# A change to a kernel

A Trainium2 kernel in raw Bass. Each change is traced through the code before it is run; then its result is given, and at the end why.

## The inputs

From the reference program:

~~~python
D_MODEL = 1024
BATCH = 1
SEQ = 256
DEPTH = 2
CHUNK = 64
D_MIX = D_MODEL
D_LRU = D_MIX // 2
LRU_BLOCKS = 8
LRU_BLOCK = D_LRU // LRU_BLOCKS
CONV_WIDTH = 4
LRU_C = 8.0
D_ATTN = D_MIX - D_LRU
HEAD_DIM = 64
N_Q_HEADS = D_ATTN // HEAD_DIM
N_KV_HEADS = 2
Q_PER_KV = N_Q_HEADS // N_KV_HEADS
D_KV = N_KV_HEADS * HEAD_DIM
WINDOW = 128
WINDOW_CHUNKS = WINDOW // CHUNK
BAND = WINDOW_CHUNKS * CHUNK
ROT_DIM = HEAD_DIM // 4
ROPE_THETA = 500000.0
MASK_VALUE = -1e30
OFF_GATE = D_LRU
OFF_Q = 2 * D_LRU
OFF_K = OFF_Q + D_ATTN
OFF_V = OFF_K + D_KV
D_IN = OFF_V + D_KV
D_FF = 2816
N_EXPERTS = 8
TOP_K = 2
D_FF_EXPERT = 2816
MOE_BLOCK = 256
N_DENSE = (DEPTH + 1) // 2
N_MOE = DEPTH // 2
DEEPNORM_ALPHA = (2 * DEPTH) ** 0.25
DEEPNORM_BETA = (8 * DEPTH) ** -0.25
LN_EPS = 1e-5
kernel_name = 'hybrid_rglru_swa_moe_deepnorm'
F32 = jnp.float32
~~~

The reference program's inputs, by name, type and shape:

~~~text
x: float32 [1, 256, 1024]
ln1_g: float32 [2, 1024]
ln1_b: float32 [2, 1024]
w_in: float32 [2, 1024, 1792]
conv_w: float32 [2, 4, 512]
conv_b: float32 [2, 512]
lru_wa: float32 [2, 8, 64, 64]
lru_ba: float32 [2, 512]
lru_wx: float32 [2, 8, 64, 64]
lru_bx: float32 [2, 512]
lru_lambda: float32 [2, 512]
attn_sink: float32 [2, 8]
w_out: float32 [2, 1024, 1024]
ln2_g: float32 [2, 1024]
ln2_b: float32 [2, 1024]
ffn_w_gate: float32 [1, 1024, 2816]
ffn_w_up: float32 [1, 1024, 2816]
ffn_w_down: float32 [1, 2816, 1024]
router_w: float32 [1, 1024, 8]
router_b: float32 [1, 8]
exp_w_gate: float32 [1, 8, 1024, 2816]
exp_w_up: float32 [1, 8, 1024, 2816]
exp_w_down: float32 [1, 8, 2816, 1024]
~~~

## The kernel

This version passes the check below. Parts that the changes do not touch are left out, as marked.

~~~python
from contextlib import ExitStack
import numpy as np
import concourse.bass as bass
from concourse import mybir
F32 = mybir.dt.float32
F32R = mybir.dt.float32r
I32 = mybir.dt.int32
U32 = mybir.dt.uint32
ALU = mybir.AluOpType
ACT = mybir.ActivationFunctionType
AX = mybir.AxisListType.X
P = 128
T = 256
NT = T // P
D = 1024
KT = D // P
DEPTH = 2
# ... lines 18 to 20 left out
HD = 64
# ... lines 22 to 27 left out
NCH = F // FC
NE = 8
ALPHA = float((2 * DEPTH) ** 0.25)
EPS = 1e-5
BIG = 1.0e6
PW = 2048
# ... lines 34 to 36 left out
SLOTS = RAW + 1
SEQ = [*range(RING, RAW), *range(RING), RAW]
SPLIT = 3
HW = PW // 2
MIXP = 11
FFP = 3 * NCH
STREAM = 2 * MIXP + FFP
# ... lines 44 to 58 left out
GATHER_AFTER = {17: 0, 20: 1}
# ... lines 60 to 78 left out
FIRST_GATHER_AFTER = {25: 0, 28: 1}
NTAB = NJ + EXTRA + 1
def piece_of(m):
    J, i = divmod(m, FFP)
    return CLASSES[J], J // 2, i
def home(J, i):
    if isinstance(J, int):
        r, at = divmod(J * FFP + i, SLOTS)
# ... lines 87 to 90 left out
    return s, J * (16 * FFP // RING) + 16 * (STREAM // RING + loads - NJ * FFP // RING + i // RING + 1)
def place(p):
    if p < STREAM:
        return p % RING, 16 * (p // RING + 1)
    return home(0, p - STREAM)
# ... lines 96 to 101 stand in the diff
    def __init__(self, eng, sem):
        self.eng, self.sem, self.base, self.k = eng, sem, 0, 0
    def link(self, ins):
        self.mark(ins)
        self.settle()
    def mark(self, ins):
        self.k += 1
        ins.then_inc(self.sem, 1)
    def settle(self):
        self.eng.wait_ge(self.sem, self.base + self.k)
def build(nc, W, x_d, par_d, wbd_d, gb_d, cst_d, rt_d, out_d):
    with ExitStack() as ctx:
        def sb(name, shape, dt=F32):
            return ctx.enter_context(nc.sbuf_tensor(name, shape, dt))
        def sem(name):
            return ctx.enter_context(nc.semaphore(name))
        raw, low = [], []
        for s in range(RAW):
            with nc.sbuf_tensor(f"raw{s}", [P, PW], F32) as raw_piece:
                raw.append(raw_piece)
            low.append(sb(f"low{s}", [P, PW], F32R))
        whi = sb("whi", [P, SPLIT, PW], F32R)
        with nc.sbuf_tensor("x", [P, NT, D], F32) as x:
            pass
        xl = sb("xl", [P, NT, D], F32R)
        with nc.sbuf_tensor("ah", [P, KT * T], F32R) as ah:
            pass
        xgh = sb("xgh", [P, KT, P], F32R)
        xg = sb("xg", [P, KT, 2 * NARROW])
        with nc.sbuf_tensor("al", [P, KT * T], F32R) as al:
            pass
        xgl = sb("xgl", [P, KT, P], F32R)
# ... lines 134 to 137 left out
        ident = sb("ident", [P, P])
# ... lines 139 to 141 left out
        sm = sb("sm", [P, 5, 16])
        bnst = sb("bnst", [P, NT, 2, 6])
        mv = sb("mv", [P, NT, 2])
        rstd = sb("rstd", [P, NT])
        eps = sb("eps", [P, 1])
        extra_i = sb("extra_i", [P, 1], I32)
        jobs_i = sb("jobs_i", [P, NTAB], I32)
# ... lines 149 to 156 stand in the diff
        yh = sb("yh", [P, D], F32R)
        with nc.sbuf_tensor("yl", [P, D], F32R) as yl:
            pass
        xr = sb("xr", [P, D])
        with nc.sbuf_tensor("xT", [P, KT, T], F32) as xT:
            pass
        xh = sb("xh", [P, NT, D], F32R)
        tabs = sb("tabs", [P, 688])
        acc = sb("acc", [P, NT, D])
        with nc.sbuf_tensor("spare", [P, PW], F32) as spare:
# ... lines 167 to 171 left out
        def region(first, n, pat=None, **kw):
# ... lines 173 to 185 left out
        gb = region(6160, 2048, pat="p (a n) -> p a n", a=2)
# ... lines 187 to 192 left out
        hs = region(0, NT * FC, pat="p (t n) -> p t n", t=NT)
        tri = rtab[:, 0:P]
# ... lines 195 to 201 stand in the diff
        lg = small(0, 16, "p (t e) -> p t e", t=NT)
        mx8 = small(16, 16, "p (t e) -> p t e", t=NT)
# ... lines 204 to 216 left out
        def tab(first, n=NE):
# ... lines 218 to 222 left out
        off, part, ej = (tab(80 + 20 * i, NTAB) for i in range(3))
# ... lines 224 to 230 left out
        bank = ctx.enter_context(nc.psum_tensor("bank", [P, 8, 512], F32))
# ... lines 232 to 235 left out
        def low_of(p):
            return low_slot(place(p)[0])
# ... lines 238 to 242 left out
        used = sem("piece_used")
# ... lines 244 to 247 left out
        wbd_in = sem("wbd_in")
        gb_in = sem("gb_in")
# ... lines 250 to 255 stand in the diff
        u_sb = sem("u_sb")
        uc_rdy = sem("uc_rdy")
# ... lines 258 to 271 left out
        yl_rdy = sem("yl_rdy")
        s_ps = sem("s_ps")
# ... lines 274 to 280 stand in the diff
        hTh0_rdy = sem("hTh_rdy_last_chunk_tile0")
        hTl0_rdy = sem("hTl_rdy_last_chunk_tile0")
        eps_rdy = sem("eps_rdy")
        xTa_rdy = sem("xTa_rdy")
        xTb_rdy = sem("xTb_rdy")
        yh_sb = sem("yh_sb")
        acc0_rdy = sem("acc0_rdy")
# ... lines 288 to 297 left out
        var_rdy = sem("var_rdy")
        std_rdy = sem("std_rdy")
# ... lines 300 to 328 left out
        xgh_rdy = sem("xgh_rdy")
        xgl_rdy = sem("xgl_rdy")
# ... lines 331 to 341 left out
        def xbank(t, g):
            return 6 * t + g
        @block.sync
        def _(sp):
# ... lines 346 to 352 left out
            with sp.Fori(1, rounds) as r:
                for s in range(RING):
                    sp.wait_ge(used, r * (2 * RING) + 2 * (s + 1 - RING))
                    sp.dma_start(raw[s][:, :], W[bass.ds(r * RING + s, 1)].rearrange("a p n -> (a p) n")
                                 ).then_inc(raw_in[s], 16)
            for m in range(NJ * FFP):
                s = SEQ[m % SLOTS]
                if FREE <= m < RAW:
                    sp.wait_ge(used, 2 * (STREAM + m - RAW + 1))
                elif m == RAW:
                    sp.wait_ge(o_ps, 2 * DEPTH)
                elif m >= SLOTS:
                    kind, n, i = piece_of(m - SLOTS)
                    if kind == "W":
                        sp.wait_ge(used, 2 * (STREAM + n * FFP + i + 1))
# ... lines 368 to 398 left out
        def _(pool):
# ... lines 400 to 402 left out
            def low(p):
                for h in range(2):
                    pool.wait_ge(hi_rdy, 2 * p + h + 1)
                    nc.gpsimd.tensor_tensor(low_of(p)[:, h * HW:(h + 1) * HW], piece_slot(place(p)[0])[:, h * HW:(h + 1) * HW],
                                            whi[:, p % SPLIT, h * HW:(h + 1) * HW].bitcast(F32),
                                            ALU.subtract).then_inc(pool_lo, 1)
# ... lines 409 to 484 left out
            for l in range(DEPTH):
                if l:
                    pool.wait_ge(x_rdy, 4 * l * NT)
                pool.dma_start(scr[:, 0:1024], wbd_d[l]).then_inc(wbd_in, 16)
                if l == DEPTH - 1:
                    pool.wait_ge(ylru_rdy, 2 * DEPTH)
                    pool.dma_start(rtab[:], rt_d).then_inc(rt_in, 16)
                pool.wait_ge(pt_ps, 4 * (l + 1))
# ... lines 493 to 498 stand in the diff
                    low(POOL_PIECES[1])
                else:
                    job_tables()
                    pool.wait_ge(freed, LAST_SPARE + (NJ // 2 - 1) * FFP + 1)
                    pool.dma_start(gbx.rearrange("p a n -> p (a n)"), gb_d[3]).then_inc(gb_in, 16)
                    pool.wait_ge(gb_in, 16 * 4)
# ... lines 505 to 509 left out
        def _(pe):
            def piece(p, h=1):
                if p in POOL_PIECES:
                    pe.wait_ge(pool_lo, 2 * POOL_PIECES.index(p) + h + 1)
                else:
                    pe.wait_ge(lo_rdy, 2 * p + h + 1)
            def transpose_x(ph, t, groups=(0, 1)):
                for g in groups:
                    if ph == 0:
                        pe.wait_ge(x_in[t], 16)
                        pe.wait_ge(ident_in, 16)
                    else:
                        pe.wait_ge(x_rdy, 2 * (NT * (ph - 1) + t) + g + 1)
                    for k in range(4):
# ... lines 524 to 529 stand in the diff
                    nc.tensor.matmul(bank[:, b, :], src[:, 0:P], src, start=True, stop=True)
            def split_ready(ph, t, g):
                pe.wait_ge(xTl_rdy, 4 * ph + 2 * t + g + 1)
            def three(out, sh, sl, mh, ml, first, last):
                nc.tensor.matmul(out, sh, mh, start=first, stop=False, skip_group_check=True)
                nc.tensor.matmul(out, sh, ml, start=False, stop=False, skip_group_check=True)
                return nc.tensor.matmul(out, sl, mh, start=False, stop=last, skip_group_check=True)
            def mixer(l):
# ... lines 538 to 542 left out
                def channels(p, b):
                    piece(p)
                    wh, wl = wslot(p)
                    for c in range(2):
                        for k in range(KT):
                            last = three(bank[:, b, c * T:(c + 1) * T], wh[:, k, c * P:(c + 1) * P],
                                         wl[:, k, c * P:(c + 1) * P], xTh[:, k, :], xTl[:, k, :], k == 0, k == KT - 1)
                            if c and k % 4 == 3:
                                last.then_inc(used, 1)
                def queries(half, t, ks=range(4)):
                    p = p0 + half
                    for k in ks:
# ... lines 555 to 559 left out
                        if t == NT - 1 and k % 2:
                            last.then_inc(used, 1)
                def rows(p, b, t):
                    wh, wl = wslot(p)
                    for k in range(KT):
# ... lines 565 to 568 left out
                        if t == NT - 1 and k % 4 == 3:
                            last.then_inc(used, 1)
                def gates(cp):
                    pe.wait_ge(wbd_in, 16 * (l + 1))
                    pe.wait_ge(uc_rdy, CT * l + 2 * cp + 2)
                    for g in range(2):
                        b = cp if g == 0 else 7 - cp
                        for c in range(2):
                            last = nc.tensor.matmul(bank[:, b, c * T:(c + 1) * T], wbd[:, g, 2 * cp + c, :],
                                                    uc[:, 2 * cp + c, :], start=True, stop=True)
                        last.then_inc(gate_ps, 1)
                if l == 0:
                    pe.wait_ge(warm_rdy, 1)
# ... lines 582 to 589 stand in the diff
                    queries(0, 0, range(2, 4))
                    queries(0, 1)
# ... lines 592 to 604 left out
                def heads(j):
                    return lambda t, k: (xTh[:, 2 * j + k, t * P:(t + 1) * P], xTl[:, 2 * j + k, t * P:(t + 1) * P])
# ... lines 607 to 656 left out
                def second(k, t, ns=(0, 1)):
                    piece(p0 + 8, k)
                    last = downmm((p0 + 8) % SPLIT, low_of(p0 + 8), k, heads(1)(t, k), False, False, t, ns)
                    if t == NT - 1 and 1 in ns:
                        last.then_inc(used, 1)
# ... lines 662 to 687 left out
                second(1, 1, (1,))
                for t in range(NT):
# ... lines 690 to 696 stand in the diff
                    last = downmm(p % SPLIT, low_of(p), k, act_t(t, k), first and k == 0, last_piece and k == 1, t)
# ... lines 698 to 704 stand in the diff
                wl = wlow[:, k * HW:(k + 1) * HW]
                for n in ns:
                    nc.tensor.matmul(bank[:, 2 + 2 * t + n, :], sh, wh[:, n * 512:(n + 1) * 512], start=st, stop=False,
                                     skip_group_check=True)
                for n in ns:
                    nc.tensor.matmul(bank[:, 2 + 2 * t + n, :], sh, wl[:, n * 512:(n + 1) * 512], start=False,
                                     stop=False, skip_group_check=True)
                for n in ns:
                    last = nc.tensor.matmul(bank[:, 2 + 2 * t + n, :], sl, wh[:, n * 512:(n + 1) * 512], start=False,
                                            stop=en, skip_group_check=True)
                return last
            def gate_up(slot, wlow, half, k, th, tl, t, b):
                wh = whi[:, slot, k * 512:(k + 1) * 512]
                wl = wlow[:, k * 512:(k + 1) * 512]
# ... lines 719 to 724 stand in the diff
                        last = nc.tensor.transpose(bank[:, 6 + t, k * P:(k + 1) * P], src(t, k), ident[:])
                last.then_inc(hT_ps, 1)
            def dense():
                def gate_up_tile(i, half, t):
                    for k in range(4):
# ... lines 730 to 739 left out
                        if t == NT - 1 and k % 2:
                            last.then_inc(used, 1)
# ... lines 742 to 753 left out
                for i, (kind, c) in enumerate(FFORDER[:T_MID]):
                    if i < 2:
                        continue
                    for t in range(NT):
                        if kind == "D":
                            if t == 0:
                                pe.wait_ge(hTl_rdy, c + 1)
                                if c == 0:
# ... lines 762 to 768 stand in the diff
                            gate_up_tile(i, "AB".index(kind), t)
                    if i in T_AFTER:
                        turn_h(T_AFTER[i])
                def part(c):
                    hh, hl = hbuf[c % 2]
                    return lambda t, k: (hh[:, t, k * P:(k + 1) * P], hl[:, t, k * P:(k + 1) * P])
                def half(p, k, c, t):
                    piece(p, k)
                    last = downmm(p % SPLIT, low_of(p), k, part(c)(t, k), False, c == NCH - 1 and k == 1, t)
                    if t == NT - 1:
                        last.then_inc(used, 1)
                def turn_last(t):
                    pe.wait_ge(h_rdy, NT * (NCH - 1) + t + 1)
                    for k in range(2):
                        last = nc.tensor.transpose(bank[:, 6 + t, k * P:(k + 1) * P], hs[:, t, k * P:(k + 1) * P],
                                                   ident[:])
# ... lines 785 to 787 left out
                turn_last(0)
                half(p, 0, NCH - 2, 0)
# ... lines 790 to 800 stand in the diff
                    for t in range(NT):
                        last = nc.tensor.matmul(bank[:, 4 + b, k * P:(k + 1) * P], x[:, t, kk * P:(kk + 1) * P],
# ... lines 803 to 824 left out
            def scatter_narrow(t):
                for n in range(2):
                    r = slice(n * NARROW, (n + 1) * NARROW)
                    nc.tensor.matmul(bank[:, 4 + n, :], ST[r, t, :], yh[r, 0:512], start=True, stop=False,
                                     skip_group_check=True)
                for n in range(2):
                    r = slice(n * NARROW, (n + 1) * NARROW)
                    nc.tensor.matmul(bank[:, 4 + n, :], ST[r, t, :], yl[r, 0:512], start=False, stop=True,
                                     skip_group_check=True).then_inc(sc_ps, 1)
            def narrow_piece(kind, c, slot, h, at):
                w = piece_slot(slot)
                for k in (2 * h, 2 * h + 1):
                    if kind == "D":
                        n = k % 2
                        last = nc.tensor.matmul(bank[n * NARROW:(n + 1) * NARROW, 2, :],
# ... lines 840 to 842 left out
                                                skip_group_check=True)
# ... lines 844 to 846 left out
                    for n in range(2):
                        last = nc.tensor.matmul(
                            bank[n * NARROW:(n + 1) * NARROW, c % 2, 0:FC].rearrange("p (a n) -> p a n", a=2),
                            xg[:, kk, at:at + NARROW], gu[:, :, n * P:(n + 1) * P], start=kk == 0, stop=kk == KT - 1,
                            skip_group_check=True)
                return last
            def between(i, J, wide, wide_before, first):
# ... lines 854 to 875 left out
                halves = FIRST_GATHER_AFTER if first else GATHER_AFTER
# ... lines 877 to 884 left out
            def wide_job(J, n, first):
# ... lines 886 to 888 left out
                for i, (kind, c) in enumerate(FFORDER):
                    slot = (STREAM + n * FFP + i) % SPLIT
                    wl = low_slot(home(J, i)[0])
                    for h in range(2):
                        pe.wait_ge(lo_rdy, 2 * (STREAM + n * FFP + i) + h + 1)
                        if kind == "D":
                            if h == 0:
                                if c == 0:
                                    if first:
                                        pe.wait_ge(cnt_rdy, 1)
                                    else:
                                        pe.wait_ge(yl_sb, J)
                                pe.wait_ge(hTl_rdy, NCH + n * NCH + c + 1)
# ... lines 902 to 907 stand in the diff
                                last = gate_up(slot, wl, "AB".index(kind), k, xgh, xgl, 0, c % 2)
                        last.then_inc(used, 1)
# ... lines 910 to 914 left out
            def narrow_job(J, n, wide_before, event, at):
# ... lines 916 to 926 left out
                for i, (kind, c) in enumerate(FFORDER):
                    slot, there = home(J, i)
                    pe.wait_ge(raw_in[slot], there)
# ... lines 930 to 943 left out
                    between(i, J, False, wide_before, False)
# ... lines 945 to 965 stand in the diff
                pe.wait_ge(mk_rdy, 1)
# ... lines 967 to 974 left out
            mixer(1)
# ... lines 976 to 981 stand in the diff
                    extra = pe.value_load(extra_i[0:1, 0:1], min_val=0, max_val=EXTRA)
# ... lines 983 to 1001 left out
        def _(act):
            act.dma_start(ident[:], cst_d[:, 0:P]).then_inc(ident_in, 16)
            def hi_half(p, h):
# ... lines 1005 to 1008 left out
                if p >= SPLIT:
                    act.wait_ge(used, 2 * (p - SPLIT) + h + 1)
# ... lines 1011 to 1015 left out
            def split_x(ph, t, groups=(0, 1)):
                for g in groups:
                    act.wait_ge(xT_ps, 4 * ph + 2 * t + g + 1)
# ... lines 1019 to 1021 left out
            def std(ph, then_hi):
                for t in range(NT):
                    act.wait_ge(var_rdy, NT * ph + t + 1)
                    if ph == 0:
                        act.wait_ge(eps_rdy, 1)
                    nc.scalar.activation(rstd[:, t:t + 1], mv[:, t, 1:2], ACT.Sqrt, bias=eps[:, 0:1]).then_inc(std_rdy, 1)
                    if t == 0 and then_hi:
# ... lines 1029 to 1040 stand in the diff
                    split_x(0, 0, (0,))
                    hi_half(0, 0)
# ... lines 1043 to 1047 left out
                    nc.scalar.activation(nsp[:, 2], nsp[:, 1], ACT.Exp, scale=-1.0).then_inc(nsp_e, 1)
                hi(p0 + 2)
                def rows_out(j, b, o):
                    act.wait_ge(used, 2 * (p0 + j + 1))
# ... lines 1052 to 1065 left out
                act.wait_ge(used, 2 * (p0 + 2))
# ... lines 1067 to 1069 left out
                for j in range(2):
                    act.wait_ge(used, 2 * (p0 + j + 3))
# ... lines 1072 to 1079 left out
                for g in range(2):
                    for c in (2 * g, 2 * g + 1):
                        nc.scalar.activation(avec[:, c, :], ri[:, 0, c, :], ACT.Exp, scale=nsp[:, 0, l, c:c + 1])
                    for c in (2 * g, 2 * g + 1):
                        last = nc.scalar.activation(tmp[:, c, :], ri[:, 0, c, :], ACT.Tanh,
                                                    scale=nsp[:, 1, l, c:c + 1])
                    last.then_inc(at_rdy, 1)
                nc.scalar.activation(junk[:, 7 + l:8 + l], ident[:, 0:1], ACT.Sqrt)
                def gelu(j):
                    act.wait_ge(used, 2 * (p0 + 6 + j))
# ... lines 1090 to 1108 left out
                for b in range(4):
                    act.wait_ge(s_max, 5 * l + b + 1)
                    for r in range(4):
                        n = 4 * b + r
                        last = nc.scalar.activation(pr[:, b, r, :], bank[:, SB[b], r * P:(r + 1) * P], ACT.Exp,
                                                    bias=sm[:, 1, n:n + 1], scale=0.125, accum_out=sm[:, 2, n:n + 1])
# ... lines 1115 to 1132 left out
            def dense():
# ... lines 1134 to 1144 left out
                for i in range(FFP):
# ... lines 1146 to 1148 left out
                    if i in H_AT:
# ... lines 1150 to 1152 left out
                        for t in range(0 if c else 1, NT):
                            if c == NCH - 1 and t == 0:
                                act.wait_ge(gu0_ps, 2)
                            else:
                                act.wait_ge(used, 2 * (MIXP + STEP[("B", c)] + 1))
# ... lines 1158 to 1160 left out
                    if i < NT:
                        act.wait_ge(x_rdy, 2 * (i + 1))
                        for n in range(2):
                            nc.scalar.activation(bank[:, 2 + 2 * i + n, :], x[:, i, n * 512:(n + 1) * 512], ACT.Copy,
                                                 scale=ALPHA).then_inc(seed_rdy, 1)
# ... lines 1166 to 1172 left out
                    if i == T_MID:
                        nc.scalar.activation(junk[:, 1:2], ident[:, 0:1], ACT.Sqrt)
# ... lines 1175 to 1177 left out
            mixer(1)
            nc.scalar.activation(junk[:, 6:7], ident[:, 0:1], ACT.Exp)
# ... lines 1180 to 1185 stand in the diff
                    if event is None:
                        act.wait_ge(xg0_ps, b + 1)
                    else:
                        act.wait_ge(xg_ps, 2 * event + b + 1)
                    nc.scalar.activation(xgh[:, 4 * b:4 * b + 4], bank[:, 4 + b, :].rearrange("p (k s) -> p k s", k=4),
                                         ACT.Copy).then_inc(xgh_rdy, 1)
# ... lines 1192 to 1202 left out
            def expert_split(J, n, i, h):
# ... lines 1204 to 1206 left out
                act.wait_ge(used, 2 * (q - SPLIT) + h + 1)
# ... lines 1208 to 1218 left out
            def wide_job(J, n, first):
# ... lines 1220 to 1222 left out
                def silu(c):
                    act.wait_ge(used, 2 * (STREAM + n * FFP + STEP[("B", c)] + 1))
# ... lines 1225 to 1249 left out
            def narrow_job(J, n, wide_before, next_wide, event):
# ... lines 1251 to 1259 left out
                for i in range(FFP):
                    if i == 0:
                        if wide_before:
                            act.wait_ge(used, 2 * (STREAM + (n + 1) * FFP))
# ... lines 1264 to 1296 left out
            for t in range(NT):
                act.wait_ge(mean_last, t + 1)
                nc.scalar.activation(dump.rearrange("p (b n) -> p b n", b=2), bank[:, LB[2 * t]:LB[2 * t] + 2, :],
                                     ACT.Square, bias=mv[:, t, 0:1], accum_out=mv[:, t, 1:2]).then_inc(ss_last, 1)
                act.wait_ge(ss_last, t + 1)
                nc.scalar.activation(rstd[:, t:t + 1], mv[:, t, 1:2], ACT.Sqrt, bias=eps[:, 0:1],
                                     scale=1.0 / D).then_inc(std_rdy, 1)
            act.wait_ge(rs_rdy, 1)
            for n in range(2):
                act.wait_ge(xc_rdy, n + 1)
                nc.scalar.activation(acc[:, 0, n * 512:(n + 1) * 512], bank[:, LB[n], :], ACT.Copy,
                                     scale=rstd[:, 0:1]).then_inc(xs_rdy, 1)
# ... lines 1309 to 1312 left out
        def _(dve):
            chain = Steps(dve, dve_step)
            link = chain.link
            V = nc.vector
            def lo_half(p, h):
                after_pool = h == 0 and p - 1 in POOL_PIECES
                if after_pool:
                    dve.wait_ge(pool_lo, 2 * POOL_PIECES.index(p - 1) + 2)
                dve.wait_ge(hi_rdy, 2 * p + h + 1)
                V.tensor_tensor(low_of(p)[:, h * HW:(h + 1) * HW], piece_slot(place(p)[0])[:, h * HW:(h + 1) * HW],
                                whi[:, p % SPLIT, h * HW:(h + 1) * HW].bitcast(F32),
                                ALU.subtract).then_inc(lo_rdy, 3 if after_pool else 1)
            def lo(p):
                for h in range(2):
                    lo_half(p, h)
            def split_x(ph, t, groups=(0, 1)):
                for g in groups:
                    dve.wait_ge(xTh_rdy, 4 * ph + 2 * t + g + 1)
                    V.tensor_tensor(xTl[:, 4 * g:4 * g + 4, t * P:(t + 1) * P],
# ... lines 1332 to 1354 stand in the diff
                def scale(t):
                    dve.wait_ge(var_rdy, NT * ph + t + 1)
                    dve.wait_ge(gb_in, 16 * (ph + 1))
                    for y, at in halves(t):
                        chain.mark(V.scalar_tensor_tensor(y, y, mv[:, t, 0:1], gb[:, 0, at], ALU.subtract, ALU.mult))
                    dve.wait_ge(std_rdy, NT * ph + t + 1)
                    link(V.reciprocal(rstd[:, t:t + 1], rstd[:, t:t + 1]))
# ... lines 1362 to 1367 stand in the diff
                if ph == 0:
# ... lines 1369 to 1381 stand in the diff
                link(V.tensor_scalar(nsp[:, 0], lam, -1.0, None, ALU.mult))
                V.tensor_tensor(nsp[:, 1], nsp[:, 0], lam, ALU.max).then_inc(nsp_rdy, 1)
# ... lines 1384 to 1398 left out
            def mixer(l):
# ... lines 1400 to 1408 left out
                dve.wait_ge(dve_step, chain.base + chain.k)
# ... lines 1410 to 1424 left out
                for j in range(2):
                    dve.wait_ge(u_sb, 2 * l + j + 1)
                    for tap in range(TAPS):
                        for c in (2 * j, 2 * j + 1):
                            w = pl[:, tap * CT + c:tap * CT + c + 1]
                            src = up[:, c, 1 + tap:1 + tap + T]
                            if tap == 0:
                                V.tensor_scalar(uc[:, c, :], src, w, pl[:, TAPS * CT + c:TAPS * CT + c + 1],
                                                ALU.mult, ALU.add).then_inc(chain.sem, 1)
                                chain.k += 1
                            else:
                                dve.wait_ge(chain.sem, chain.base + chain.k - 1)
                                ins = V.scalar_tensor_tensor(uc[:, c, :], src, w, uc[:, c, :], ALU.mult, ALU.add)
                                if tap == TAPS - 1:
                                    ins.then_inc(uc_rdy, 1)
                                    if c % 2 == 0:
                                        dve.wait_ge(chain.sem, chain.base + chain.k)
                                else:
                                    ins.then_inc(chain.sem, 1)
# ... lines 1444 to 1448 left out
                heads = qkv[:, :, 0:10 * HD].rearrange("p t (h d) -> p t h d", h=10)
# ... lines 1450 to 1496 left out
                dve.wait_ge(used, 2 * (p0 + 7))
# ... lines 1498 to 1530 left out
                for g in range(2):
                    lo_half(p0 + 9, g)
                    dve.wait_ge(yh_rdy, 3 * l + 2 + g)
                    V.tensor_tensor(xTl[:, 4 + 2 * g:6 + 2 * g, :], bank[:, g, :].rearrange("p (r t) -> p r t", r=2),
                                    xTh[:, 4 + 2 * g:6 + 2 * g, :].bitcast(F32), ALU.subtract).then_inc(yl_rdy, 1)
                lo(p0 + 10)
                dve.wait_ge(used, 2 * (p0 + 9))
# ... lines 1538 to 1541 left out
            def dense():
                def low_h(c):
                    dve.wait_ge(hTh_rdy, c + 1)
                    hh, hl = hbuf[c % 2]
                    V.tensor_tensor(hl, bank[:, 6:8, 0:FC], hh.bitcast(F32), ALU.subtract).then_inc(hTl_rdy, 1)
                def low_last(t):
# ... lines 1548 to 1552 left out
                    V.tensor_tensor(hl[:, t, :], bank[:, 6 + t, 0:FC], hh[:, t, :].bitcast(F32),
                                    ALU.subtract).then_inc(hTl_rdy if t else hTl0_rdy, 1)
                for i in range(FFP):
# ... lines 1556 to 1565 left out
                    lo_half(MIXP + i + 2, 0)
                    if i == T_MID:
                        low_last(1)
                    lo_half(MIXP + i + 2, 1)
                norm(1, MIXP + FFP)
# ... lines 1571 to 1577 stand in the diff
                                 rb.unsqueeze(1).broadcast_to([P, NT, NE]), ALU.add))
            for t in range(NT):
                chain.mark(V.max(mx8[:, t, :], lg[:, t, :]))
            chain.settle()
            for t in range(NT):
                chain.mark(V.max_index(ix8[:, t, :].bitcast(U32), mx8[:, t, :], lg[:, t, :]))
            chain.settle()
            V.tensor_tensor(tw[:, 0, :], mx8[:, :, 1], mx8[:, :, 0], ALU.subtract).then_inc(tw_in, 1)
# ... lines 1586 to 1594 left out
            def tables():
# ... lines 1596 to 1601 left out
                for t in range(NT):
                    link(V.tensor_scalar(wt_e[:, t], oh[:, 0, t, :], tw[:, 2, t:t + 1], None, ALU.mult))
                    ins = V.scalar_tensor_tensor(wt_e[:, t], oh[:, 1, t, :], tw[:, 3, t:t + 1], wt_e[:, t],
# ... lines 1605 to 1613 left out
                        ins = V.tensor_scalar(S[:, t, n:2 * n], iota[:, 0:n], more[t], None, ALU.is_equal)
                ins.then_inc(S_rdy, 1)
# ... lines 1616 to 1623 stand in the diff
            def add_up(count, t, n, b, w):
                dve.wait_ge(sc_ps, count)
                sl = acc[:, t, n * 512:(n + 1) * 512]
                V.scalar_tensor_tensor(sl, bank[:, b, :], w, sl, ALU.mult, ALU.add).then_inc(acc_rdy, 1)
            def expert_split(n, i, h):
# ... lines 1629 to 1632 left out
                V.tensor_tensor(low_slot(s)[:, h * HW:(h + 1) * HW], piece_slot(s)[:, h * HW:(h + 1) * HW],
                                whi[:, q % SPLIT, h * HW:(h + 1) * HW].bitcast(F32), ALU.subtract).then_inc(lo_rdy, 1)
            def y_low(J, wide_before):
                dve.wait_ge(yh_sb, J)
                if wide_before:
                    V.tensor_tensor(yl[:], bank[:, 2:4, :].rearrange("p b n -> p (b n)"), yh[:].bitcast(F32),
                                    ALU.subtract).then_inc(yl_sb, 1)
                else:
                    V.tensor_tensor(yl[:, 0:512], bank[:, 2, :], yh[:, 0:512].bitcast(F32),
                                    ALU.subtract).then_inc(yl_sb, 1)
            def wide_job(J, n, first):
# ... lines 1644 to 1646 left out
                def low_h(c):
                    dve.wait_ge(hTh_rdy, NCH + n * NCH + c + 1)
                    V.tensor_tensor(htl[:, c % 2, :], bank[:, 6, 0:FC], hth[:, c % 2, :].bitcast(F32),
                                    ALU.subtract).then_inc(hTl_rdy, 1)
# ... lines 1651 to 1696 left out
                        for h in range(2):
                            expert_split(n + 1, i, h)
# ... lines 1699 to 1706 stand in the diff
                    dve.wait_ge(tab_rdy, 3)
                if CLASSES[J] == "W":
# ... lines 1709 to 1723 left out
            chain.sem, chain.base, chain.k = dve_tail, 0, 0
# ... lines 1725 to 1736 left out
            dve.wait_ge(gb_in, 16 * 4)
            dve.wait_ge(mean_last, NT)
            for t in range(NT):
                dve.wait_ge(std_rdy, NT * 3 + t + 1)
                V.reciprocal(rstd[:, t:t + 1], rstd[:, t:t + 1]).then_inc(rs_rdy, 1)
                for n in range(2):
                    y = bank[:, LB[2 * t + n], :]
                    ins = V.scalar_tensor_tensor(y, y, mv[:, t, 0:1], gbx[:, 0, n * 512:(n + 1) * 512],
# ... lines 1745 to 1751 left out
            for n in range(2):
                V.scalar_tensor_tensor(acc[:, 1, n * 512:(n + 1) * 512], bank[:, LB[2 + n], :], rstd[:, 1:2],
                                       gbx[:, 1, n * 512:(n + 1) * 512], ALU.mult, ALU.add).then_inc(x_rdy, 1)
def pack_weights(v):
    W = np.empty((NPIECE, P, PW), np.float32)
    at = 0
# ... lines 1758 to 1790 left out
def kernel(**inputs):
# ... lines 1792 to 1809 left out
    gb = np.empty((2 * DEPTH, P, 2, D), np.float32)
    for l in range(DEPTH):
        for a in range(2):
            gb[2 * l + a, :, 0] = v[f"ln{a + 1}_g"][l]
            gb[2 * l + a, :, 1] = v[f"ln{a + 1}_b"][l]
    cst = np.zeros((P, P + 64), np.float32)
    cst[:, 0:P] = np.eye(P)
    inv = (500000.0 ** (-np.arange(0, ROT, 2, dtype=np.float32) / np.float32(ROT))).astype(np.float32)
    ang = (np.arange(T, dtype=np.float32)[:, None] * inv[None, :]).reshape(NT, P, ROT // 2)
# ... lines 1819 to 1830 stand in the diff
    arrays = {k: np.ascontiguousarray(a) for k, a in arrays.items()}
    aps = [nc.dram_tensor(k, a.shape, F32, kind="ExternalInput").ap() for k, a in arrays.items()]
    out = nc.dram_tensor("out_d", (NT, P, D), F32, kind="ExternalOutput").ap()
    build(nc, *aps, out)
    r = run(nc, [arrays], core_ids=[0])
    return r.results[0]["out_d"].reshape(1, T, D)
~~~

## The check

Each version is built for the chip and then run in the instruction-level simulator with its race detector on. The run must end, and the outputs must be finite and agree with the reference within bounds. A version can fail by a data race, a semaphore race, a deadlock, NaN or inf, wrong values, a read of memory that it has not written, or a refusal by the build. The simulator fills memory that was never written with NaN and refuses most reads of bytes that still belong to an earlier tile.

## Change 1, to the kernel above

~~~diff
--- before.py
+++ after.py
@@ -96,6 +96,7 @@
 WARM = {"start": 8, "x1": 5, "mixer": 0, "dense": 0, "last_mixer": 0, "tile": 4, "tile2": 2, "split": 3, "rank": 7,
         "slots": 3}
 POOL_PIECES = (MIXP + 1, MIXP + FFP + 1)
+RTW = 3 * P + KT * NE + NE + 2 * KT
 CHANW = TAPS * CT + 4 * CT
 PARW = CHANW + 2 * NH
 class Steps:
@@ -149,8 +150,8 @@
         junk = sb("junk", [P, 11])
         with nc.sbuf_tensor("scr", [P, 10384], F32) as scr:
             pass
-        rtab = sb("rtab", [P, 3 * P + KT * NE + NE])
-        msc = sb("msc", [P, 272])
+        rtab = sb("rtab", [P, RTW])
+        msc = sb("msc", [P, 256])
         S = sb("S", [P, NT, P], F32R)
         ST = sb("ST", [P, NT, P], F32R)
         he = sb("he", [P, FC])
@@ -195,7 +196,9 @@
         ones = rtab[:, P:2 * P]
         iota = rtab[:, 2 * P:3 * P]
         rw = rtab[:, 3 * P:3 * P + KT * NE]
-        rb = rtab[:, 3 * P + KT * NE:]
+        rb = rtab[:, 3 * P + KT * NE:3 * P + KT * NE + NE]
+        gainT = rtab[:, RTW - 2 * KT:RTW - KT]
+        shiftT = rtab[:, RTW - KT:RTW]
         def small(first, n, pat=None, **kw):
             r = msc[:, first:first + n]
             return r.rearrange(pat, **kw) if pat else r
@@ -250,6 +253,7 @@
         rt_in = sem("rt_in")
         warm_rdy = sem("warm_rdy")
         x_rdy = sem("x_rdy")
+        x1_step = sem("x1_times_gain")
         xT_ps = sem("xT_ps")
         xTh_rdy = sem("xTh_rdy")
         xTl_rdy = sem("xTl_rdy")
@@ -274,7 +278,10 @@
         s_max = sem("s_max")
         s_exp = sem("s_exp")
         es_rdy = sem("es_rdy")
-        y0_ps = sem("y0_ps")
+        y_ps = sem("y_ps_tile_half")
+        z_rdy = sem("centred_scaled_half0_rdy")
+        z1_rdy = sem("centred_scaled_half1_rdy")
+        nm_rdy = sem("minus_mean_over_std_rdy")
         seed_rdy = sem("seed_rdy")
         res_rdy = sem("res_rdy")
         hT0_ps = sem("hT_ps_last_chunk_tile0")
@@ -493,6 +500,14 @@
                 pool.dma_start(gb.rearrange("p a n -> p (a n)"), gb_d[2 * l]).then_inc(gb_in, 16)
                 if l == 0:
                     low(POOL_PIECES[0])
+                if l == DEPTH - 1:
+                    pool.wait_ge(gb_in, 16 * 3)
+                    for n in range(2):
+                        h = slice(n * 512, (n + 1) * 512)
+                        pool.wait_ge(xT_ps, 12 + 2 + n + 1)
+                        nc.gpsimd.tensor_tensor(x[:, 1, h], x[:, 1, h], gb[:, 0, h], ALU.mult).then_inc(x1_step, 1)
+                        pool.wait_ge(x1_step, n + 1)
+                        nc.gpsimd.tensor_tensor(x[:, 1, h], x[:, 1, h], gb[:, 1, h], ALU.add).then_inc(x_rdy, 1)
                 pool.wait_ge(x_rdy, 2 * NT * (2 * l + 1))
                 if l == 0:
                     pool.dma_start(gb.rearrange("p a n -> p (a n)"), gb_d[1]).then_inc(gb_in, 16)
@@ -524,6 +539,12 @@
                         last = nc.tensor.transpose(bank[:, xbank(t, g), k * P:(k + 1) * P],
                                                    x[:, t, (4 * g + k) * P:(4 * g + k + 1) * P], ident[:])
                     last.then_inc(xT_ps, 1)
+            def transpose_z(g):
+                pe.wait_ge(z1_rdy if g else z_rdy, 1)
+                for k in range(4):
+                    last = nc.tensor.transpose(bank[:, xbank(1, g), k * P:(k + 1) * P],
+                                               x[:, 1, (4 * g + k) * P:(4 * g + k + 1) * P], ident[:])
+                last.then_inc(xT_ps, 1)
             quiet = htl[:, :, :].rearrange("p t n -> p (t n)")
             def keep_warm(n, b, src=ah[:, 4 * T:4 * T + 512]):
                 for _ in range(n):
@@ -582,8 +603,8 @@
                     keep_warm(WARM["start"], 6, quiet)
                 else:
                     keep_warm(WARM["dense"], 6)
-                transpose_x(2 * l, 0)
                 if l == 0:
+                    transpose_x(0, 0)
                     keep_warm(WARM["x1"], 5, quiet)
                     queries(0, 0, range(2))
                     transpose_x(0, 1)
@@ -690,7 +711,10 @@
                     pe.wait_ge(res_rdy, 4 * l + 2 * t + 2)
                     for j in range(2, 4):
                         pe.wait_ge(yl_rdy, 4 * l + j + 1)
-                        down(p0 + 7 + j, heads(j), False, j == 3, t)
+                        if j == 3 and l == DEPTH - 1:
+                            down_last(p0 + 10, heads(j), t, 2 * l)
+                        else:
+                            down(p0 + 7 + j, heads(j), False, j == 3, t)
             def down(p, act_t, first, last_piece, t):
                 for k in range(2):
                     piece(p, k)
@@ -698,7 +722,19 @@
                     if t == NT - 1:
                         last.then_inc(used, 1)
                 if last_piece and t == 0:
-                    last.then_inc(y0_ps, 1)
+                    last.then_inc(y_ps, 1)
+            def down_last(p, act_t, t, ph):
+                order = [(0, 0), (0, 1), (1, 0), (1, 1)] if t or ph == 1 else [(0, 0), (1, 0), (0, 1), (1, 1)]
+                for n, k in order:
+                    if n == 0:
+                        piece(p, k)
+                    last = downmm(p % SPLIT, low_of(p), k, act_t(t, k), False, k == 1, t, (n,))
+                    if t == NT - 1 and n == 1:
+                        last.then_inc(used, 1)
+                    elif k == 1:
+                        last.then_inc(y_ps, 1)
+                    if t == NT - 1 and (n, k) in ((0, 1), (1, 0)):
+                        transpose_x(ph + 1, 0, (n,))
             def downmm(slot, wlow, k, parts, st, en, t, ns=(0, 1)):
                 sh, sl = parts
                 wh = whi[:, slot, k * HW:(k + 1) * HW]
@@ -719,6 +755,18 @@
                 kk = 4 * half + k
                 return three(bank[:, b, :], th[:, kk, t * P:(t + 1) * P], tl[:, kk, t * P:(t + 1) * P],
                              wh, wl, kk == 0, kk == KT - 1)
+            def first_products(slot, wlow):
+                wh = [whi[:, slot, k * 512:(k + 1) * 512] for k in range(2)]
+                pe.wait_ge(xgh_rdy, 1)
+                for k in range(2):
+                    nc.tensor.matmul(bank[:, 0, :], xgh[:, k, :], wh[k], start=k == 0, stop=False, skip_group_check=True)
+                    nc.tensor.matmul(bank[:, 0, :], xgh[:, k, :], wlow[:, k * 512:(k + 1) * 512], start=False, stop=False,
+                                     skip_group_check=True)
+                pe.wait_ge(xgl_rdy, 1)
+                for k in range(2):
+                    last = nc.tensor.matmul(bank[:, 0, :], xgl[:, k, :], wh[k], start=False, stop=False,
+                                            skip_group_check=True)
+                return last
             def transpose_h(src, nt):
                 for t in range(nt):
                     for k in range(2):
@@ -762,7 +810,7 @@
                                     pe.wait_ge(seed_rdy, 2 * NT)
                             hh, hl = hbuf[c % 2]
                             down(MIXP + i, lambda t, k: (hh[:, t, k * P:(k + 1) * P], hl[:, t, k * P:(k + 1) * P]),
-                                 False, c == NCH - 1, t)
+                                 False, False, t)
                         else:
                             if kind == "A":
                                 pe.wait_ge(h_rdy, NT * (c - 1) + t + 1)
@@ -790,11 +838,11 @@
                 turn_last(1)
                 half(p, 1, NCH - 2, 0)
                 pe.wait_ge(hTl0_rdy, 1)
-                down(p + 1, part(NCH - 1), False, True, 0)
+                down_last(p + 1, part(NCH - 1), 0, 1)
                 half(p, 0, NCH - 2, 1)
                 half(p, 1, NCH - 2, 1)
                 pe.wait_ge(hTl_rdy, NCH)
-                down(p + 1, part(NCH - 1), False, True, 1)
+                down_last(p + 1, part(NCH - 1), 1, 1)
             def gather_first(b):
                 for k in range(4):
                     kk = 4 * b + k
@@ -902,6 +950,10 @@
                             last = downmm(slot, wl, h, (hth[:, c % 2, h * P:(h + 1) * P], htl[:, c % 2, h * P:(h + 1) * P]),
                                           c == 0 and h == 0, c == NCH - 1 and h == 1, 0)
                         else:
+                            if first and i == 0 and h == 0:
+                                last = first_products(slot, wl)
+                                last.then_inc(used, 1)
+                                continue
                             if c == 0 and h == 0:
                                 pe.wait_ge(xgl_rdy, 2 * n + "AB".index(kind) + 1)
                             for k in (2 * h, 2 * h + 1):
@@ -945,21 +997,21 @@
             def router():
                 def logits(t):
                     for g in range(2):
-                        if t == 1 and g == 1:
-                            pe.wait_ge(xTb_rdy, 1)
-                        else:
-                            pe.wait_ge(xTa_rdy, 2 * t + g + 1)
+                        if t == 0:
+                            pe.wait_ge(xTa_rdy, g + 1)
                         for k in range(4 * g, 4 * g + 4):
+                            if t:
+                                pe.wait_ge(xTb_rdy if g else xTa_rdy, k % 4 + 1 + 2 * (1 - g))
                             last = nc.tensor.matmul(bank[:, 3, (3 + t) * NE:(4 + t) * NE], xT[:, k, t * P:(t + 1) * P],
                                                     rw[:, k * NE:(k + 1) * NE], start=k == 0, stop=k == KT - 1)
                     last.then_inc(lg_ps, 1)
                 keep_warm(WARM["last_mixer"], 6)
-                transpose_x(3, 0)
                 pe.wait_ge(rt_in, 16)
                 keep_warm(WARM["tile"], 3, quiet)
                 logits(0)
                 keep_warm(WARM["tile2"], 6, quiet)
-                transpose_x(3, 1)
+                transpose_z(0)
+                transpose_z(1)
                 keep_warm(WARM["split"], 4, quiet)
                 logits(1)
                 keep_warm(WARM["rank"], 4)
@@ -976,6 +1028,7 @@
             router()
             pe.wait_ge(S_rdy, 1)
             for b in range(2):
+                pe.wait_ge(x_rdy, 2 * NT * (2 * DEPTH - 1) - 1 + b)
                 gather_first(b)
             for J in range(NJ):
                 if J == NJ - 2:
@@ -1029,12 +1082,21 @@
                         hi_half(then_hi, 1)
                     if ph < 2:
                         split_x(ph + 1, t)
-                    if ph == 2:
-                        for g in range(2 - t):
-                            act.wait_ge(xT_ps, 12 + 2 * t + g + 1)
-                            nc.scalar.activation(xT[:, 4 * g:4 * g + 4, t * P:(t + 1) * P],
-                                                 bank[:, xbank(t, g), :].rearrange("p (k t) -> p k t", k=4),
+                    if ph == 2 and t == 0:
+                        for g in range(2):
+                            act.wait_ge(xT_ps, 12 + g + 1)
+                            nc.scalar.activation(xT[:, 4 * g:4 * g + 4, 0:P],
+                                                 bank[:, xbank(0, g), :].rearrange("p (k t) -> p k t", k=4),
                                                  ACT.Copy).then_inc(xTa_rdy, 1)
+                    elif ph == 2:
+                        act.wait_ge(nm_rdy, 1)
+                        nc.scalar.activation(x[:, 1, 512:D], bank[:, 5, :], ACT.Identity, bias=mv[:, 0, 0:1],
+                                             scale=rstd[:, 1:2]).then_inc(z1_rdy, 1)
+                        act.wait_ge(rt_in, 16)
+                        act.wait_ge(xT_ps, 12 + 3)
+                        for k in range(4):
+                            nc.scalar.activation(xT[:, k, P:T], bank[:, xbank(1, 0), k * P:(k + 1) * P], ACT.Identity,
+                                                 bias=shiftT[:, k:k + 1], scale=gainT[:, k:k + 1]).then_inc(xTa_rdy, 1)
             def mixer(l):
                 p0 = l * (MIXP + FFP)
                 if l == 0:
@@ -1180,6 +1242,7 @@
             act.wait_ge(tw_in, 1)
             nc.scalar.activation(tw[:, 1, :], tw[:, 0, :], ACT.Exp).then_inc(tw_e, 1)
             for t in range(NT):
+                act.wait_ge(x_rdy, 2 * (NT * 2 + t + 1))
                 nc.scalar.activation(acc[:, t, :], x[:, t, :], ACT.Copy, scale=ALPHA).then_inc(acc0_rdy, 1)
             def rows_wide(event):
                 for b in range(2):
@@ -1332,23 +1395,27 @@
                                     bank[:, xbank(t, g), :].rearrange("p (k t) -> p k t", k=4),
                                     xTh[:, 4 * g:4 * g + 4, t * P:(t + 1) * P].bitcast(F32),
                                     ALU.subtract).then_inc(xTl_rdy, 1)
-            def copy_x(t):
-                dve.wait_ge(xT_ps, 12 + 2 * t + 2)
-                V.tensor_copy(xT[:, 4:8, t * P:(t + 1) * P],
-                              bank[:, xbank(t, 1), :].rearrange("p (k t) -> p k t", k=4)).then_inc(xTb_rdy, 1)
+            def copy_z():
+                dve.wait_ge(rt_in, 16)
+                dve.wait_ge(xT_ps, 12 + 4)
+                for k in range(4, KT):
+                    V.tensor_scalar(xT[:, k, P:T], bank[:, xbank(1, 1), (k - 4) * P:(k - 3) * P], gainT[:, k:k + 1],
+                                    shiftT[:, k:k + 1], ALU.mult, ALU.add).then_inc(xTb_rdy, 1)
             def halves(t):
                 return [(bank[:, 2 + 2 * t + n, :], slice(n * 512, (n + 1) * 512)) for n in range(2)]
             def residual(t):
                 for y, at in halves(t):
                     V.scalar_tensor_tensor(y, x[:, t, at], ALPHA, y, ALU.mult, ALU.add).then_inc(res_rdy, 1)
             def norm(ph, last_piece):
-                def sums(t):
-                    if t == 0:
-                        dve.wait_ge(y0_ps, ph + 1)
-                    else:
-                        dve.wait_ge(used, 2 * last_piece)
-                    for n, (y, at) in enumerate(halves(t)):
-                        chain.mark(V.bn_stats(bnst[:, t, n, :], y))
+                def sums(t, ns=(0, 1)):
+                    for n in ns:
+                        if t == 0:
+                            dve.wait_ge(y_ps, 3 * ph + n - 1 if ph else 1)
+                        elif ph and n == 0:
+                            dve.wait_ge(y_ps, 3 * ph + 1)
+                        else:
+                            dve.wait_ge(used, 2 * last_piece)
+                        chain.mark(V.bn_stats(bnst[:, t, n, :], halves(t)[n][0]))
                 def stats(t):
                     chain.settle()
                     V.bn_aggr(mv[:, t, :], bnst[:, t].rearrange("p a b -> p (a b)")).then_inc(var_rdy, 1)
@@ -1362,6 +1429,15 @@
                     for y, at in halves(t):
                         V.scalar_tensor_tensor(x[:, t, at], y, rstd[:, t:t + 1], gb[:, 1, at],
                                                ALU.mult, ALU.add).then_inc(x_rdy, 1)
+                def centre_and_scale():
+                    dve.wait_ge(var_rdy, NT * ph + 2)
+                    dve.wait_ge(std_rdy, NT * ph + 2)
+                    link(V.reciprocal(rstd[:, 1:2], rstd[:, 1:2]))
+                    V.scalar_tensor_tensor(mv[:, 0, 0:1], mv[:, 1, 0:1], -1.0, rstd[:, 1:2], ALU.mult,
+                                           ALU.mult).then_inc(nm_rdy, 1)
+                    y, at = halves(1)[0]
+                    V.tensor_scalar(x[:, 1, at], y, mv[:, 1, 0:1], rstd[:, 1:2], ALU.subtract,
+                                    ALU.mult).then_inc(z_rdy, 1)
                 sums(0)
                 stats(0)
                 scale(0)
@@ -1369,13 +1445,17 @@
                     lo_half(last_piece, 1)
                 if ph < 2:
                     split_x(ph + 1, 0)
-                sums(1)
-                stats(1)
-                scale(1)
-                if ph < 2:
+                    sums(1)
+                    stats(1)
+                    scale(1)
                     split_x(ph + 1, 1)
                 else:
-                    copy_x(1)
+                    sums(1, (0,))
+                    lo_half(STREAM, 0)
+                    sums(1, (1,))
+                    stats(1)
+                    centre_and_scale()
+                    copy_z()
             def softplus():
                 dve.wait_ge(par_in, 16)
                 lam = par[:, :, TAPS * CT + 3 * CT:TAPS * CT + 4 * CT]
@@ -1571,7 +1651,6 @@
             mixer(0)
             dense()
             mixer(1)
-            lo_half(STREAM, 0)
             dve.wait_ge(lg_ps, NT)
             dve.wait_ge(rt_in, 16)
             link(V.tensor_tensor(lg[:], bank[:, 3, 3 * NE:5 * NE].rearrange("p (t e) -> p t e", t=NT),
@@ -1616,8 +1695,8 @@
             def low_x(t):
                 dve.wait_ge(xh_rdy, t + 1)
                 V.tensor_tensor(xl[:, t, :], x[:, t, :], xh[:, t, :].bitcast(F32), ALU.subtract).then_inc(xl_rdy, 1)
-            def rows_wide(J, n):
-                for b in range(2):
+            def rows_wide(J, n, halves_of_rows=(0, 1)):
+                for b in halves_of_rows:
                     dve.wait_ge(xgh_rdy, 2 * n + b + 1)
                     V.tensor_tensor(xgl[:, 4 * b:4 * b + 4], bank[:, 4 + b, :].rearrange("p (k s) -> p k s", k=4),
                                     xgh[:, 4 * b:4 * b + 4].bitcast(F32), ALU.subtract).then_inc(xgl_rdy, 1)
@@ -1699,8 +1778,10 @@
             one_hot([ps_e[:, t, FIRST:FIRST + 1] for t in range(NT)], WIDE)
             lo_half(STREAM, 1)
             tables()
-            rows_wide(0, 0)
-            lo(STREAM + 1)
+            rows_wide(0, 0, (0,))
+            lo_half(STREAM + 1, 0)
+            rows_wide(0, 0, (1,))
+            lo_half(STREAM + 1, 1)
             dve.wait_ge(acc0_rdy, NT)
             for J in range(NJ):
                 if J == 1:
@@ -1819,12 +1900,14 @@
     tab = cst[:, P:].reshape(P, NT, 2, 2, ROT // 2)
     for a, fn in enumerate((np.cos, np.sin)):
         tab[:, :, a] = fn(ang).transpose(1, 0, 2)[:, :, None, :]
-    rt = np.zeros((P, 3 * P + KT * NE + NE), np.float32)
+    rt = np.zeros((P, RTW), np.float32)
     rt[:, 0:P] = np.triu(np.ones((P, P)), 1)
     rt[:, P:2 * P] = 1.0
     rt[:, 2 * P:3 * P] = np.arange(P)
     rt[:, 3 * P:3 * P + KT * NE] = v["router_w"][0].reshape(KT, P, NE).transpose(1, 0, 2).reshape(P, KT * NE)
-    rt[:, 3 * P + KT * NE:] = v["router_b"][0]
+    rt[:, 3 * P + KT * NE:RTW - 2 * KT] = v["router_b"][0]
+    rt[:, RTW - 2 * KT:RTW - KT] = v["ln1_g"][1].reshape(KT, P).T
+    rt[:, RTW - KT:] = v["ln1_b"][1].reshape(KT, P).T
     nc = bacc.Bacc("TRN2", target_bir_lowering=False, num_devices=1, dynamic_dma_scratch_size=1024)
     arrays = {"W": W, "x_d": x, "par_d": par, "wbd_d": wbd.reshape(DEPTH, P, 1024),
               "gb_d": gb.reshape(2 * DEPTH, P, 2 * D), "cst_d": cst, "rt_d": rt}
~~~

### Trace

1. Hunks in the diff's order.
- RTW adds 16 columns to `rtab`; `msc` goes from 272 to 256.
- `gainT` and `shiftT` are views of the last 16 `rtab` columns.
- New semaphores: `x1_step`, `y_ps` (for `y0_ps`), `z_rdy`, `z1_rdy`, `nm_rdy`.
- Pool multiplies and adds `x[:, 1]` by halves and raises `x_rdy`.
- PE gains `transpose_z` (banks 6, 7), `down_last` with tile 0's transposes inside, `first_products` (bank 0), per-k logits waits, and an `x_rdy` wait before `gather_first`.
- ACT: `std` writes half 1 of `x[:, 1]` from bank 5 and `xT` k 0..3; an `x_rdy` wait precedes `acc`.
- DVE: split `sums`, `centre_and_scale`, `copy_z`, `lo_half(STREAM, 0)` moved into the norm, `rows_wide` interleaved.
- Host: `rt` is filled to RTW.

2. Space and table. `rtab` grows by 64 bytes per partition and `msc` shrinks by 64, so the sum is unchanged. RTW = 384+64+8+16 = 472. `rb` is 448:456, `gainT` 456:464, `shiftT` 464:472, and the host fills exactly those. `reshape(KT, P).T` puts channel k*128+p at [p, k], as a transposed block needs. Most `small` offsets are left out, so the 256 limit is not provable here. Both readers, ACT and `copy_z`, have `wait_ge(rt_in, 16)`.

3. Do the `y_ps` counts fit? Mixer 0 raises it once: 1. Dense t=0 has order (0,0),(0,1),(1,0),(1,1), with `elif k == 1` raising at (0,1) and (1,1): 2, 3. At t=1, (0,1) gives 4, and both n=1 steps raise `used`. Mixer 1 gives 5, 6, then 7. DVE waits `3 * ph + n - 1`: 2, 3 for ph 1 and 5, 6 for ph 2; tile 1 half 0 waits 4 and 7. All agree. `used` still rises twice for the last piece, at (1,0) after (0,0), and at (1,1), so each weight half is finished when counted.

4. Can the transposes inside `down_last` hang PE? In ph 1, `transpose_x(2, 0, (0,))` waits `x_rdy` 5, which `scale(0)` gives after `y_ps` 3, raised in tile 0's pass. ACT and DVE `split_x(2, 0)` then need only `xT_ps` 9 and 10, issued before (1,1). In ph 2 the waits are 9 and 10, from `scale(0)` after `y_ps` 6. DVE's next wait, `y_ps` 7, precedes the first transpose. `used` for the last piece comes after x_rdy 10, and nothing printed before `scale(0)` needs it. No cycle.

5. Banks of those transposes are 0 and 1. In mixer 1, DVE's last reads are `bank[:, g, :]` with `yl_rdy`; PE waited for `4 * l + 3 + 1` before j=3. In dense, PE passed `hTl_rdy` NCH, which follows the use of the gate results. DVE's `sums` and `scale` meanwhile read 2, 3 or 4, and PE writes 5: different banks, which the Trainium skill's PSUM page allows. Operands: ph 2 goes to `xT`, while the running product reads `xTh`/`xTl`; ph 1 rewrites `xTh`, while the running product reads `hbuf`. No printed overlap.

6. Does the moved `lo_half(STREAM, 0)` deadlock? It stands before `stats(1)` and waits `hi_rdy` 2*STREAM+1. ACT's std at t=1 waits `var_rdy` 6, so the high half must be issued before that. Its `used` wait is 2*(STREAM-3)+1, piece p0+8, freed earlier by `second`. `std` runs `hi_half(then_hi, 1)` under `t == 0`, and half 0 has to precede half 1; the call's argument for ph 2 is left out. The printed lines show no cycle, but this point is not closed in print.

7. Tile 1 statistics. The DVE link settles `rstd[:, 1:2]`; then `mv[:, 0, 0:1]` gets -mean*rstd and raises `nm_rdy`. The old mean in that byte was read by `scale(0)`, whose marks were settled by its link. ACT computes y*rstd - mean*rstd from bank 5, equal to DVE's (y-mean)*rstd from bank 4. Bank 5 was finished at `used`, and its bn_stats precedes `var_rdy`. The prior reads of `x[:, 1]` in `residual` precede via `res_rdy`, PE and `used`.

8. `transpose_z`: halves wait `z_rdy`, `z1_rdy`, and raise `xT_ps` to 15 and 16 after 13 and 14 for tile 0. ACT waits 15 and reads bank 6; DVE waits 16 and reads bank 7. ACT adds four to `xTa_rdy`, from 2 to 6; PE waits k+3: 3..6. `xTb_rdy` goes 1..4, matching k%4+1. `keep_warm(..., 3)` overwrites bank 3 only after x_rdy 10; bank 4 only after z_rdy; `gather_first` uses bank 5 after z1_rdy.

9. Pool. Half n waits `xT_ps` 15+n, so PE has finished reading that z half and its writer is ordered before it. The add waits `x1_step` n+1, so its read of the product follows the multiply's write. Both operands are SBUF fp32; `gb` is complete at 48. `x_rdy` 11 and 12 follow DVE's 9 and 10, since PE waited 10 before those transposes. Two engines share the semaphore but are ordered; DVE's final increments come after `acc0_rdy`.

10. Later readers of `x[:, 1]`: ACT's `acc` waits 10 and 12; `gather_first` waits 11 for columns 0..511 and 12 for the rest; Pool waits 12 itself. `low_x` writes `xl` over `x` after `xh_rdy`, on ACT after those waits. `xh` overlays `xT`; `tw_in` follows `lg_ps`, so the logits have read it.

11. `first_products`: k 0 and 1 lie in the first xgh half, `xgh_rdy` 1 and `xgl_rdy` 1 cover them, `start=k == 0`. The h=1 step continues with k 2, 3 of the same half, and B waits `xgl_rdy` 2. `used` is raised once before `continue`. On DVE, `lo_half(STREAM + 1, 0)` between row halves needs `hi_rdy`, which depends on `used`, not on xgl.

12. Forecast: all printed counts and waits close. The riskiest new access is Pool's in-place write of `x[:, 1, h]`, closed by `pool.wait_ge(xT_ps, 12 + 2 + n + 1)` and the reader waits on 11 and 12. What stays open is left-out code: the place of STREAM's first high half and the `small` offsets. A pass is expected.

Verdict before the run: it passes the check (chance of passing: 82 in 100).

### Result

The version failed with a data race.

~~~text
RaceCondition: Single-core race (core 0)
WRITE(acc) without proper synchronization with prior op READ(scr) which is Pool instruction #18, but this WRITE is only synchronized with Pool instructions through #14.
Prior Instruction I-2547 :  PL TensorTensor wait:S[xT_ps]>=15 out=[dt.float32@x_set+1024:[[2048, 128], [1, 512]]] in=[dt.float32@x_set+1024:[[2048, 128], [1, 512]], dt.float32@scr_set+6160:[[10384, 128], [1, 512]]] op=AluOpType.mult  update:S[x1_times_gain]++1
Current Instruction I-9466 : ACT Activation wait:S[x_rdy]>=10 out=[dt.float32@acc_set:[[2048, 128], [1, 1024]]] in=[dt.float32@x_set:[[2048, 128], [1, 1024]], 0, 1.4142135623730951, 0] func=ActivationFunctionType.Copy  update:S[acc0_rdy]++1
~~~

## Trying a fix

Pool's first multiply reads `gb[:, 0, 0:512]`, scr columns 6160 to 6671; ACT's `acc` copy waits only for `x_rdy` 10. `scr` is released before `rtab`, so later tensors reuse its bytes. With FC likely 256, `acc` starts at 472+256+256+256+256+1024+1024+2048+688 = 6280, inside `gb`. DVE's increments supply 10; Pool's adds supply 11 and 12. The change moved these `gb` reads to Pool; step 10 checked `x[:, 1]` but not the overlay. Tile 0's copy is to wait for 12: tile 0 of `acc` also reaches `gb[:, 0, 512:1024]`, which Pool's second multiply reads after raising 11. Tile 1 already waits for 12. The last 120 `tabs` columns overlap `gb` too; whether DVE writes there is not printed, so DVE gets the same wait after `tw_in`.

~~~diff
--- before.py
+++ after.py
@@ -1243,5 +1243,5 @@
             nc.scalar.activation(tw[:, 1, :], tw[:, 0, :], ACT.Exp).then_inc(tw_e, 1)
             for t in range(NT):
-                act.wait_ge(x_rdy, 2 * (NT * 2 + t + 1))
+                act.wait_ge(x_rdy, 6 * NT)
                 nc.scalar.activation(acc[:, t, :], x[:, t, :], ACT.Copy, scale=ALPHA).then_inc(acc0_rdy, 1)
             def rows_wide(event):
@@ -1663,4 +1663,5 @@
             chain.settle()
             V.tensor_tensor(tw[:, 0, :], mx8[:, :, 1], mx8[:, :, 0], ALU.subtract).then_inc(tw_in, 1)
+            dve.wait_ge(x_rdy, 6 * NT)
             link(V.tensor_copy(ixf[:], ix8[:].bitcast(U32)))
             ids = iota[:, 0:NE].unsqueeze(1).unsqueeze(1).broadcast_to([P, 2, NT, NE])
~~~

A count of 12 includes both Pool adds, each after its multiply's `x1_step` increment, so every Pool read of `gb` precedes the `acc` copies and DVE's later writes. Pool needs only `xT_ps` 16 by then, which DVE's `copy_z` has already waited for, so no cycle appears. No count or space changes. The remaining risk is a second fault in left-out code that this race hid. Chance of passing: 85 in 100.

The patched version passed the check.

The run confirms that the order is complete in the simulator; the patched version was not run on a chip. Waiting for 12 in ACT cures the race, and gives up the overlap of tile 0's `acc` copy with Pool's work on tile 1. DVE's wait rests on a guess at left-out `tabs` writers: no printed line shows the need. With FC as 256, the last 120 `tabs` columns meet only `gb[:, 0, 0:120]`, which among Pool's instructions the first multiply alone reads, so a wait for `x1_step` 1 would cover them and 12 orders more than that overlap needs.

## Why change 1 failed

The deciding rule, a write with no order after another engine's read of the same bytes, comes from the message. Before the change DVE did tile 1's gain and shift, and PE's transposes, `lg_ps` and `tw_in` came after them; now the router bypasses Pool. The Trainium skill's architecture page calls unsynchronised access to the same memory a real hazard, so a late Pool on a chip could multiply by residual values (not run).

The trace in hindsight. Step 10 went wrong. Its "ACT's `acc` waits 10 and 12" checked only the source `x` of that activation; the destination was never asked about. Step 9 called `gb` "complete at 48", which covers its writer, but not who overwrites it next. The aliasing was noticed for `xl` over `x` and `xh` over `xT`, not for the buffers after `scr`.

The printed allocation order, `gb = region(6160, 2048, ...)` and the wait values were enough to suspect it. The body of `region` and the value of `FC` stand in left-out lines; the message settles that `gb` lies in `scr`.

Step 12 named the in-place `x` write as riskiest; its waits do close, but the multiply's other operand carried the fault. Its "all printed counts and waits close" was false, and it was wrong to leave only left-out code as open. Step 4's "comes after x_rdy 10" holds only for the second of the last piece's two `used` increments; the first, at (1,0), stands after the wait for 9 and before the one for 10, and no cycle follows from it. The patched version keeps Pool's work and the counts of steps 3, 8 and 9 as they were.

To carry over. When work moves to another engine, take every operand it reads, find which later buffers reuse those bytes, and check that every writer of them is ordered after the new reader, directly or through other waits, rather than only after the data it consumes itself.
